# A change to a kernel

A Trainium2 kernel in raw Bass. Each change is traced through the code before it is run; then its result is given, and at the end why.

## The inputs

From the reference program:

~~~python
D_MODEL = 1024
BATCH = 1
SEQ = 512
DEPTH = 2
EPS = 1e-6
BLOCK = 128
MLA_HEADS = 8
MLA_Q_LORA = 256
MLA_KV_LORA = 128
MLA_NOPE = 64
MLA_ROPE = 32
MLA_V = 64
ROPE_BASE = 10000.0
DIL_HEADS = 8
DIL_HEAD_DIM = 64
DIL_PATTERNS = ((128, 1), (512, 4), (2048, 16))
SWA_Q_HEADS = 16
SWA_KV_HEADS = 2
SWA_HEAD_DIM = 64
SWA_WINDOW = 128
D_FF = -(-8 * D_MODEL // (3 * 256)) * 256
N_EVEN = (DEPTH + 1) // 2
N_ODD = DEPTH // 2
MIX_IN_A = MLA_Q_LORA + MLA_KV_LORA + MLA_ROPE
MIX_IN_B = 3 * DIL_HEADS * DIL_HEAD_DIM
MIX_IN = MIX_IN_A + MIX_IN_B
MIX_OUT = MLA_HEADS * MLA_V + DIL_HEADS * DIL_HEAD_DIM
MLA_QK = MLA_NOPE + MLA_ROPE
SWA_QKV = (SWA_Q_HEADS + 2 * SWA_KV_HEADS) * SWA_HEAD_DIM
SWA_OUT = SWA_Q_HEADS * SWA_HEAD_DIM
N_A = DEPTH // 2
N_B = DEPTH - N_A
GLA_HEADS = 4
GLA_DK = (D_MODEL // 2) // GLA_HEADS
GLA_DV = D_MODEL // GLA_HEADS
GLA_GATE_RANK = 16
GLA_TAU = 16.0
GLA_CHUNK = 64
GLA_SPLITS = list(np.cumsum(GLA_COLS)[:-1].tolist())
DIFF_HEADS = 8
def setup_inputs(seed=0):
    out = dict(first_inputs(seed))
    for name, value in second_inputs(seed + 1).items():
        if name != "x":
            out[name + "_2"] = value
    return out
def setup_inputs(seed=0):
    import zlib
    import numpy as np
    out = dict(_drawn_inputs(seed))
    spreads = {}
    factors = {'e_q_norm': 5.362,
     'e_kv_norm': 3.152,
     'a_head_norm_2': 5.027,
     'kv_norm_2': 6.968,
     'k_norm_2': 8.0,
     'b_norm_2': 8.0,
     'b_q_norm_2': 8.0,
     'b_head_norm_2': 7.574}
    for name, (base, spread) in spreads.items():
        noise = np.random.default_rng([zlib.crc32(name.encode()), seed]).standard_normal(out[name].shape)
        drawn = base * np.exp(spread * noise) if base else spread * noise
        out[name] = __import__('jax').numpy.asarray(drawn.astype(out[name].dtype))
    for name, factor in factors.items():
        out[name] = (out[name] * factor).astype(out[name].dtype)
    return out
~~~

## The kernel

This version passes the check below. Parts that the changes do not touch are left out, as marked.

~~~python
from contextlib import ExitStack
import numpy as np
import concourse.bass as bass
from concourse import mybir
F32 = mybir.dt.float32
F32R = mybir.dt.float32r
U32 = mybir.dt.uint32
ACT = mybir.ActivationFunctionType
ALU = mybir.AluOpType
P = 128
TOK = 512
TB = TOK // P
# ... lines 13 to 27 left out
GAINS = {}
_at = 0
for _name, _n in (("attn0", 8), ("attn1", 8), ("ffn0", 8), ("ffn1", 8), ("final", 8), ("e_q", 2),
                  ("e_kv", 1), ("a", 8), ("a_head", 2), ("kv", 8), ("k", 1), ("b", 8), ("q", 1),
                  ("b_head", 1), ("mlp0", 8), ("mlp1", 8), ("b_gate", 4), ("sinks", 16)):
    GAINS[_name] = _at
    _at += _n
NGAINS = _at
# ... lines 36 to 66 left out
def _build(nc, dram, ctx):
# ... lines 68 to 71 left out
        st = make(chunks, *args)
# ... lines 73 to 113 left out
    gains = sb("gains", [P, NGAINS])
# ... lines 115 to 161 left out
    (g_b, g_q0, g_q1, g_k0, g_k1, g_v0, g_v1, g_g0, g_g1, g_tmp0, g_tmp1, g_e0, g_e1,
     g_ks0, g_ks1, g_qs0, g_qs1, g_at, g_masks, g_cum0, g_cum1, g_r1, g_hroot), _ = area("gla", [
# ... lines 164 to 172 left out
    g_qe, g_kt, g_ktt, g_s, g_y = sq[:, 0, :], sq[:, 1, :], sq[:, 2, :], sq[:, 3, 0:256], xf
# ... lines 174 to 184 left out
    ps = ctx.enter_context(nc.psum_tensor("ps", [P, 8, TOK], F32))
# ... lines 186 to 275 left out
    norm_sems = sems("norm", "squared summed totaled logged rstd scaled rounded split")
# ... lines 277 to 286 left out
    class Norm:
        def __init__(self, nt, src, outs, root):
            n = nt * len(outs)
            self.s = marks(norm_sems, dict(squared=nt, summed=nt, totaled=0, logged=1, rstd=1, scaled=n,
# ... lines 291 to 293 left out
    def norm_act(act, N, ready):
# ... lines 295 to 297 left out
        for t in range(N.nt):
            act.activation(sq[:, t % 4, :], N.src(t), ACT.Square).then_inc(s["squared"].sem, 1)
# ... lines 300 to 310 left out
    def norm_dve(dve, N):
# ... lines 312 to 316 left out
        def scale(m):
# ... lines 318 to 320 left out
            dve.scalar_tensor_tensor(out=xf[:, m % 2, :], in0=N.src(t), scalar=gains[:, g + t:g + t + 1],
# ... lines 322 to 329 left out
    def norm_pe(pe, N):
        s = N.s
        for t in range(N.nt):
            wait_for(pe, s["squared"], t + 1)
            pe.matmul(ps[:, N.bank, :], ones[:, :], sq[:, t % 4, :], start=(t == 0),
                      stop=(t == N.nt - 1)).then_inc(s["summed"].sem, 1)
    class Fold:
        def __init__(self, after, hi, lo, weight, inner=None, more=False, turn=False):
# ... lines 338 to 340 left out
            self.s = marks(norm_sems, dict(rounded=2 * KD if more else KD, split=2 * KD if more else KD,
                                           squared=k * steps, summed=k * (KD - 1), totaled=k, logged=k,
# ... lines 343 to 350 left out
    def gain(name):
        return lambda t: gains[:, GAINS[name] + t:GAINS[name] + t + 1]
# ... lines 353 to 358 left out
    def fold_act(act, F, n):
# ... lines 360 to 363 left out
        if F.inner:
            if n >= 2:
                wait_for(act, s["summed"], 2 * n - 2)
            act.activation(sq[:, 0 if n else 2, :], h[:, n, :], ACT.Square).then_inc(s["squared"].sem, 1)
            act.activation(sq[:, 1 if n else 3, :], h[:, n, :], ACT.Square, scale=F.inner(n))\
               .then_inc(s["squared"].sem, 1)
# ... lines 370 to 372 left out
        act.activation(sq[:, 0:R.nt, :] if n else sq[:, 2:2 + R.nt, :], h[:, n * R.nt:(n + 1) * R.nt, :],
                       ACT.Square).then_inc(s["squared"].sem, 1)
    def fold_dve(dve, F, n):
# ... lines 376 to 379 left out
        if F.inner:
            for j in range(2 if n else 0):
                wait_for(dve, s["squared"], 2 * n + j + 1)
# ... lines 383 to 386 left out
        wait_for(dve, s["squared"], n + 1)
# ... lines 388 to 400 left out
    def input_square(act, F, t):
        if t >= 4:
            wait_for(act, F.s["summed"], t - 3)
        act.activation(sq[:, SQUARE_AT[t], :], h[:, t, :], ACT.Square).then_inc(F.s["squared"].sem, 1)
# ... lines 405 to 407 left out
    def input_sum(dve, F, t):
        wait_for(dve, F.s["squared"], t + 1)
# ... lines 410 to 474 left out
        def __init__(self, st, kt, nt, xs, ready, before=0, prev=None, flip=0):
# ... lines 476 to 719 left out
        A.kind, A.st, A.pairs, A.scale, A.first_out = kind, st, pairs, scale, first_out
# ... lines 721 to 767 left out
        def tile(bank, w_h, w_l, col, x, ks, n=KD):
# ... lines 769 to 1040 left out
    def att_dve(dve, pairs, R):
        def neg_sinks(A, p):
            g = GAINS["sinks"] + 2 * p
            dve.tensor_scalar(A.neg[p % 2][:, :], gains[:, g:g + 2], -1.0, None, ALU.mult).then_inc(sinks_ready, 1)
# ... lines 1045 to 1205 left out
    G = sems("gla", "tables z_taken pre_made biased absed exped1 logged combined scanned q_made "
             "q_taken k_taken v0_made v_taken g_taken cum_taken diff e ks qs products merged zeroed "
             "eb qe dlast elast kt_made kt_turned ktt_taken upd_made state out_made squared summed "
             "gated hlogged hrstd hy hy2 rounded split sum_made sum_high sum_low")
# ... lines 1210 to 1212 left out
    Q2, K2, V2, G2, CUM2 = (g_q0, g_q1), (g_k0, g_k1), (g_v0, g_v1), (g_g0, g_g1), (g_cum0, g_cum1)
# ... lines 1214 to 1280 left out
        for hd in range(4):
# ... lines 1282 to 1286 left out
    def gla_gate_act(act):
# ... lines 1288 to 1293 left out
        for hd in range(4):
            act.wait_ge(G["pre_made"], hd + 1)
            g = GAINS["b_gate"] + hd
            act.activation(sq[:, hd, :], ps[:, 4 + hd, :], ACT.Identity, bias=gains[:, g:g + 1])\
# ... lines 1298 to 1324 left out
        for hd in range(4):
# ... lines 1326 to 1342 left out
    def gla_values(act, hd, j):
# ... lines 1344 to 1349 left out
        wait_past(act, G["out_made"], 4 * (hd - 1))
# ... lines 1351 to 1353 left out
    def gla_gates(dve, hd, js=range(2)):
        for j in js:
            dve.wait_ge(w_used, st_gla.base + 4 * hd + 3 + j)
            wait_past(dve, G["hy2"], 2 * (hd - 1))
            dve.tensor_tensor(G2[hd % 2][:, j, :], ps[:, j, :], rstd[:, :], ALU.mult).then_inc(G["g_taken"], 1)
# ... lines 1359 to 1374 left out
    def gla_pe(pe):
        def step(hd, st, nx, prev):
# ... lines 1377 to 1415 left out
            wait_past(pe, G["hy"], 2 * hd)
            for t in range(TB):
                if t > 0:
                    pe.wait_ge(G["state"], 3 * hd + t)
                for dv in range(2):
                    o = ps[:, 6 + dv, t * P:(t + 1) * P]
                    last = pe.matmul(o, V2[st][:, t, dv * P:(dv + 1) * P], g_at[:, t * P:(t + 1) * P],
                                     start=True, stop=(t == 0))
                    if t > 0:
                        last = pe.matmul(o, g_s[:, dv * P:(dv + 1) * P], g_qe[:, t * P:(t + 1) * P],
                                         start=False, stop=True)
                last.then_inc(G["out_made"], 1)
# ... lines 1428 to 1446 left out
        def sums(hd):
            for dv in range(2):
                pe.wait_ge(G["squared"], 2 * hd + dv + 1)
                pe.matmul(ps[:, 4, :], ones[:, :], g_y[:, dv, :], start=(dv == 0), stop=(dv == 1))\
# ... lines 1451 to 1454 left out
    def gla_act(act):
        def square(hd):
            act.wait_ge(G["out_made"], 4 * hd + 4)
            wait_past(act, G["split"], 2 * hd)
            for dv in range(2):
                act.activation(g_y[:, dv, :], ps[:, 6 + dv, :], ACT.Square).then_inc(G["squared"], 1)
        def root(hd):
            act.wait_ge(G["summed"], 2 * hd + 2)
            act.activation(g_hroot[:, :], ps[:, 4, :], ACT.Ln, bias=eps[:, 0:1], scale=1.0 / 256)\
               .then_inc(G["hlogged"], 1)
            act.wait_ge(G["hlogged"], hd + 1)
            act.activation(g_hroot[:, :], g_hroot[:, :], ACT.Exp, scale=-0.5).then_inc(G["hrstd"], 1)
        def rounded(hd):
            for dv in range(2):
                act.wait_ge(G["hy2"], 2 * hd + dv + 1)
                act.activation(oh[:, 2 * hd + dv, :], g_y[:, dv, :], ACT.Copy).then_inc(G["rounded"], 1)
        def high_part(hd):
            act.wait_ge(G["sum_made"], hd + 1)
            act.activation(xfr[:, 1, :], g_y[:, 0, :], ACT.Copy).then_inc(G["sum_high"], 1)
# ... lines 1474 to 1477 left out
        def step(hd, st, nx, prev):
# ... lines 1479 to 1489 left out
                if prev:
                    if lv == 0:
                        square(prev[0])
                    elif lv == 1 and hd == 1:
                        high_part(prev[0])
                    elif lv == (3 if hd == 1 else 2):
                        if not nx:
                            round_weights(act, st_gla.base + 4 * hd + 4)
                        root(prev[0])
                    elif lv == (4 if hd == 1 else 3):
                        rounded(prev[0])
                if nx and nx[0] < LAST:
                    if lv == 5:
                        gla_values(act, nx[0], 0)
                if lv == (1 if nx else 5):
                    round_weights(act, st_gla.base + 4 * hd + 5)
                elif lv == 4 and nx:
                    round_weights(act, st_gla.base + 4 * hd + 6)
                elif lv == 6 and nx and nx[0] < LAST:
                    round_weights(act, st_gla.base + 4 * hd + 7)
            act.wait_ge(G["ks"], NL * (hd + 1) - 1)
            act.wait_ge(G["qs"], NL * (hd + 1) - 1)
            act.activation(E[1][:, :], CUM2[st][:, :], ACT.Exp, scale=1.0 / GLA_TAU).then_inc(G["eb"], 1)
            act.wait_ge(G["dlast"], hd + 1)
            act.activation(TMP[1][:, :], TMP[1][:, :], ACT.Exp, scale=1.0 / GLA_TAU).then_inc(G["elast"], 1)
            if nx and nx[0] == LAST:
                gla_values(act, nx[0], 0)
                round_weights(act, st_gla.base + 4 * hd + 7)
            act.wait_ge(G["kt_turned"], hd + 1)
            wait_past(act, G["upd_made"], 3 * hd)
            act.activation(g_ktt[:, :], ps[:, 4, :], ACT.Copy).then_inc(G["ktt_taken"], 1)
            if nx and nx[0] < LAST:
                gla_values(act, nx[0], 1)
            act.wait_ge(G["g_taken"], 2 * hd + 2)
            act.activation(G2[st][:, :, :], G2[st][:, :, :], ACT.Silu).then_inc(G["gated"], 1)
            log_exp(act)
            if nx and nx[0] == LAST:
                gla_values(act, nx[0], 1)
            else:
                round_weights(act, st_gla.base + 4 * hd + (8 if nx else 6))
        attention_steps(4, lambda *a: None, step, tail)
    def gla_dve(dve):
        def merge(hd, n):
            dve.wait_ge(G["products"], NP * hd + n + 1)
            wait_past(dve, G["merged"], NP * hd + n)
            if n == 0:
                wait_past(dve, G["out_made"], 4 * hd)
            m = n - 1 if n else NL
            stand_alone(dve.copy_predicated(
                g_at[:, :].rearrange("p (a b) -> p a b", a=TB),
                g_masks[:, m:m + 1, :].broadcast_to([P, TB, P]),
                ps[:, 2 + n % 2, :].rearrange("p (a b) -> p a b", a=TB))).then_inc(G["merged"], 1)
        def add_squares(hd):
            dve.wait_ge(G["squared"], 2 * hd + 2)
            dve.tensor_tensor(g_y[:, 0, :], g_y[:, 0, :], g_y[:, 1, :], ALU.add).then_inc(G["sum_made"], 1)
        def low_part(hd):
            dve.wait_ge(G["sum_high"], hd + 1)
            dve.tensor_tensor(xfr[:, 0, :], g_y[:, 0, :], xfr[:, 1, :].bitcast(F32), ALU.subtract)\
               .then_inc(G["sum_low"], 1)
        def scale(hd):
            dve.wait_ge(G["hrstd"], hd + 1)
            for dv in range(2):
                scale_half(hd, dv)
            for dv in range(2):
                gate_half(hd, dv)
        def split(hd):
            for dv in range(2):
                split_half(hd, dv)
        def scale_half(hd, dv):
            g = GAINS["a_head"] + dv
            dve.scalar_tensor_tensor(out=g_y[:, dv, :], in0=ps[:, 6 + dv, :], scalar=gains[:, g:g + 1],
                                     in1=g_hroot[:, :], op0=ALU.mult, op1=ALU.mult).then_inc(G["hy"], 1)
        def gate_half(hd, dv):
            dve.wait_ge(G["gated"], hd + 1)
            dve.wait_ge(G["hy"], 2 * hd + dv + 1)
            dve.tensor_tensor(g_y[:, dv, :], g_y[:, dv, :], G2[hd % 2][:, dv, :], ALU.mult)\
               .then_inc(G["hy2"], 1)
        def split_half(hd, dv):
            dve.wait_ge(G["rounded"], 2 * hd + dv + 1)
            to = oh[:, 2 * hd + dv, :]
# ... lines 1570 to 1582 stand in the diff
            dve.wait_ge(G["k_taken"], hd + 1)
            for lv, s_ in enumerate(LEVELS):
                n = NL * hd + lv
                dve.wait_ge(G["e"], 2 * n + 2)
                dve.wait_ge(G["q_taken"], hd + 1)
                if lv >= 2:
                    dve.wait_ge(G["products"], NP * hd + lv)
                e = bview(E[lv % 2][:, :], s_)
                dve.tensor_tensor(bview(KS[lv % 2][:, :], s_)[:, :, 0:s_], bview(K2[st][:, :], s_)[:, :, 0:s_],
                                  e[:, :, 0:s_], ALU.mult).then_inc(G["ks"], 1)
                dve.tensor_tensor(bview(QS[lv % 2][:, :], s_)[:, :, s_:2 * s_],
                                  bview(Q2[st][:, :], s_)[:, :, s_:2 * s_], e[:, :, s_:2 * s_],
                                  ALU.mult).then_inc(G["qs"], 1)
                if lv + 2 < NL:
                    gla_diff(dve, hd, lv + 2)
                elif lv + 2 == NL:
                    b4 = CUM2[st][:, :].rearrange("p (a b) -> p a b", a=TB)
                    last4 = b4[:, :, P - 1:P].broadcast_to([P, TB, P])
                    dve.tensor_tensor(TMP[1][:, :].rearrange("p (a b) -> p a b", a=TB), last4, b4,
                                      ALU.subtract).then_inc(G["dlast"], 1)
                if lv == 2 and not nx:
                    split_weights(dve, st_gla.base + 4 * hd + 4)
                merge(hd, lv)
                if lv == (2 if nx else 6):
                    split_weights(dve, st_gla.base + 4 * hd + 5)
                elif lv == 5 and nx:
                    split_weights(dve, st_gla.base + 4 * hd + 6)
                if hd == LAST and lv in (2, 3):
                    gla_gates(dve, LAST, (lv - 2,))
                if hd == 1:
                    if lv == 0:
                        add_squares(prev[0])
                    elif lv == 1:
                        low_part(prev[0])
                    elif lv == 3:
                        scale(prev[0])
                    elif lv == 4:
                        split(prev[0])
                elif prev:
                    if lv == 2:
                        scale(prev[0])
                    elif lv == 3:
                        split(prev[0])
                if nx and lv == 1:
                    gla_query(dve, nx[0])
                if nx and lv == 3:
                    gla_key(dve, nx[0])
                if lv in (0, 4) and 3 * hd + lv // 4 < KD:
                    final_dve(dve, 3 * hd + lv // 4)
            dve.wait_ge(G["elast"], hd + 1)
            dve.tensor_tensor(g_kt[:, :], K2[st][:, :], TMP[1][:, :], ALU.mult).then_inc(G["kt_made"], 1)
            dve.wait_ge(G["eb"], hd + 1)
            dve.tensor_tensor(g_qe[:, :], Q2[st][:, :], E[1][:, :], ALU.mult).then_inc(G["qe"], 1)
            merge(hd, NL)
            if nx:
                gla_begin(dve, nx[0])
                split_weights(dve, st_gla.base + 4 * hd + 7)
            for t in range(TB - 1):
                if t == 2 and 3 * hd + 2 < KD:
                    final_dve(dve, 3 * hd + 2)
                dve.wait_ge(G["upd_made"], 3 * hd + t + 1)
                dve.wait_ge(G["out_made"], 4 * hd + t + 1)
                if t == 0:
                    dve.tensor_copy(g_s[:, :], ps[:, 5, 0:256]).then_inc(G["state"], 1)
                else:
                    dve.wait_ge(G["state"], 3 * hd + t)
                    dve.scalar_tensor_tensor(out=g_s[:, :], in0=g_s[:, :],
                                             scalar=E[1][:, t * P + P - 1:t * P + P], in1=ps[:, 5, 0:256],
                                             op0=ALU.mult, op1=ALU.add).then_inc(G["state"], 1)
            if nx:
                if nx[0] < LAST:
                    split_weights(dve, st_gla.base + 4 * hd + 8)
                    gla_gates(dve, nx[0])
            else:
                split_weights(dve, st_gla.base + 4 * hd + 6)
        attention_steps(4, lambda *a: None, step, tail)
    L = sems("lam", "loaded dots exped made")
    F = sems("diff", "blocks_rounded q_high q_low k_high k_low v_staged v_placed q_made raw_staged squared sums_made logged rooted q_staged k_staged "
             "scored masked exped inverted p_scaled normed turned pt_copied pv_done o_taken")
    H = sems("hn", "high low squared summed logged rooted scaled rounded split")
# ... lines 1663 to 1676 left out
    def lambda_dve(dve):
# ... lines 1678 to 1691 left out
        dve.tensor_scalar(lam[:, 5:6], gains[:, GAINS["b_head"]:GAINS["b_head"] + 1], 1.0 - LAMBDA_INIT,
# ... lines 1693 to 1723 left out
    def diff_pe(pe):
# ... lines 1725 to 1741 left out
        def sums(p, which):
            pe.wait_ge(F["blocks_rounded"], 1)
            pe.wait_ge(F["raw_staged"], 2 * p + which + 1)
            if which and not key_split(p):
                pe.wait_ge(F["squared"], 2 * p + 2)
# ... lines 1747 to 1849 left out
    def diff_act(act):
        def square(p, which):
# ... lines 1852 to 1855 left out
            act.activation(sq[:, which, :], f_raw[:, which, :], ACT.Square).then_inc(F["squared"], 1)
            if which and not key_split(p):
                return
            act.wait_ge(F["squared"], 2 * p + which + 1)
# ... lines 1860 to 1893 left out
        def output_square(p):
            act.wait_ge(F["sums_made"], clip(2 * p + 6, 2 * NHD))
            wait_past(act, H["summed"], p)
            act.activation(sq[:, 0, :], ps[:, O_BANK, :], ACT.Square).then_inc(H["squared"], 1)
            act.wait_ge(H["squared"], p + 1)
# ... lines 1899 to 1972 left out
    def diff_dve(dve):
        def raw(p, which):
# ... lines 1975 to 1979 left out
            wait_past(dve, F["squared"], 2 * p - 1 + which)
# ... lines 1981 to 1992 left out
        def normed(p, st, which):
            to, g, nm = ((FQ[st], "q", "q_staged"), (FK[st], "k", "k_staged"))[which]
            dve.wait_ge(F["rooted"], 2 * p + which + 1)
            dve.scalar_tensor_tensor(out=to[:, :], in0=f_raw[:, which, :],
                                     scalar=gains[:, GAINS[g]:GAINS[g] + 1],
# ... lines 1998 to 2027 left out
        def head_scale(p):
            dve.wait_ge(H["rooted"], p + 1)
            dve.wait_ge(H["squared"], p + 1)
# ... lines 2031 to 2104 left out
    n_cq = Norm(2, lambda t: lraw[:, t, :], [(e_cqh, e_cql, GAINS["e_q"])], e_q1[:, 0, :])
    n_ck = Norm(1, lambda t: lraw[:, 2 + t, :], [(e_ckh, e_ckl, GAINS["e_kv"])], e_q1[:, 0, :])
# ... lines 2107 to 2119 left out
    def _(sp):
# ... lines 2121 to 2130 left out
        sp.dma_start(gains[:, :], dram["gains"]).then_inc(gains_loaded, 16)
# ... lines 2132 to 2216 left out
    def _(dve):
# ... lines 2218 to 2220 left out
        dve.tensor_tensor(fin_a, gains[:, GAINS["final"]:GAINS["final"] + KD], gains[:, GAINS["a"]:GAINS["a"] + KD],
# ... lines 2222 to 2272 left out
    for hd in range(8):
# ... lines 2274 to 2280 left out
        for hd in (pair, pair + 8):
# ... lines 2282 to 2294 left out
def lay_out(v):
# ... lines 2296 to 2305 left out
        for hd in (2 * pr, 2 * pr + 1):
# ... lines 2307 to 2351 left out
    both = np.concatenate([a["b_w_q_2"][0], a["w_kv_2"]], axis=1)
# ... lines 2353 to 2362 left out
    parts = {
# ... lines 2364 to 2366 left out
        "a_head": tiles(a["a_head_norm_2"][0]), "kv": tiles(a["kv_norm_2"]), "k": twice(a["k_norm_2"]),
# ... lines 2368 to 2371 left out
    arrays["gains"] = np.ascontiguousarray(np.concatenate([parts[n] for n in GAINS], axis=1))
# ... lines 2373 to 2385 left out
~~~

## The check

Each version is built for the chip and then run in the instruction-level simulator with its race detector on. The run must end, and the outputs must be finite and agree with the reference within bounds. A version can fail by a data race, a semaphore race, a deadlock, NaN or inf, wrong values, a read of memory that it has not written, or a refusal by the build. The simulator fills memory that was never written with NaN and refuses most reads of bytes that still belong to an earlier tile.

## Change 1, to the kernel above

~~~diff
--- before.py
+++ after.py
@@ -1570,13 +1570,18 @@
             dve.tensor_tensor(ol[:, 2 * hd + dv, :], g_y[:, dv, :], to.bitcast(F32), ALU.subtract)\
                .then_inc(G["split"], 1)
         def tail(hd, st):
+            dve.wait_ge(G["out_made"], 4 * hd + 4)
+            dve.wait_ge(G["gated"], hd + 1)
+            for dv in range(2):
+                g = GAINS["a_head"] + dv
+                dve.scalar_tensor_tensor(out=G2[st][:, dv, :], in0=ps[:, 6 + dv, :], scalar=gains[:, g:g + 1],
+                                         in1=G2[st][:, dv, :], op0=ALU.mult, op1=ALU.mult).then_inc(G["hy"], 1)
             dve.wait_ge(G["hrstd"], hd + 1)
-            scale_half(hd, 0)
-            gate_half(hd, 0)
-            scale_half(hd, 1)
-            split_half(hd, 0)
-            gate_half(hd, 1)
-            split_half(hd, 1)
+            for dv in range(2):
+                dve.wait_ge(G["hy"], 2 * hd + dv + 1)
+                dve.tensor_tensor(g_y[:, dv, :], G2[st][:, dv, :], g_hroot[:, :], ALU.mult).then_inc(G["hy2"], 1)
+            for dv in range(2):
+                split_half(hd, dv)
         def step(hd, st, nx, prev):
             if hd == 0:
                 dve.wait_ge(G["q_taken"], 1)
~~~

### Trace

1. The diff has one hunk, the body of `tail(hd, st)` on the vector queue.
- Added waits: `G["out_made"]` at 4*hd+4 and `G["gated"]` at hd+1.
- Added loop: two `scalar_tensor_tensor` reading PSUM banks 6 and 7, a `gains` column and `G2[st]`, writing `G2[st]` in place, each adding one to `G["hy"]`.
- Kept: the wait on `G["hrstd"]`, now after the PSUM reads.
- Replaced: `scale_half` and `gate_half` by two `tensor_tensor` of `G2[st]` and `g_hroot` into `g_y`, each adding one to `G["hy2"]`.
- Reordered: both `split_half` calls come last.

2. Which heads pass through here? `attention_steps(4, ...)` drives `step(hd, st, nx, prev)`. Heads 0, 1 and 2 are finished as `prev[0]` inside the next step, through `scale` and `split`. The tail is left with head 3. The body of `attention_steps` is left out, but the head 3 arithmetic fits the counters. For hd = 3 the waits are `out_made` 16, `gated` 4, `hrstd` 4, `hy` 7 and 8, `rounded` 7 and 8.

3. First added wait: is `out_made` 16 reachable and sufficient for the matmul writes? The matrix engine does `last.then_inc(G["out_made"], 1)` once per t, four per head, so 16 comes after t = 3 of head 3. The increment is attached to the last matmul of the pair dv = 0, 1, and matmuls complete in program order by the Trainium skill's TensorE page. Banks 6 and 7 are therefore fully written. The write-to-read edge holds.

4. Second added wait: does `gated` 4 cover `G2`? The scalar queue runs `act.activation(G2[st][:, :, :], G2[st][:, :, :], ACT.Silu).then_inc(G["gated"], 1)` in step 3, after `g_taken` 8. So both halves of `G2[1]` are written under that name before the vector queue reads them. In `gla_act` the Silu stands inside `step`, before the tail, and nothing printed makes it depend on the vector tail. No cycle arises there.

5. Are the operands of the added `scalar_tensor_tensor` legal? in0 is `ps[:, 6 + dv, :]`, [128, 512] in PSUM. in1 is `G2[st][:, dv, :]`, of the shape `gla_gates` writes from `ps[:, j, :]`. The scalar is [P, 1]. There is one PSUM tensor input and one SBUF tensor input, so the rule of at most one PSUM tensor holds, and all operands start at partition 0. Output equals in1 with the same pattern, element for element, and the PSUM operand rules out the 2-port modes that upset overlapping operands. The following `tensor_tensor` has two SBUF inputs in the same quadrant. All are legal.

6. Does the algebra survive? Before: (o · gain · rstd) · silu. After: (o · gain · silu) · rstd. The factors are the same, with gain column `GAINS["a_head"] + dv`, and only fp32 rounding order differs. No value is missing.

7. Are the counts intact? `hy` gains two per head: 6 after heads 0 to 2, then 7 and 8. The loop waits `dve.wait_ge(G["hy"], 2 * hd + dv + 1)`, that is 7 for dv = 0 and 8 for dv = 1. Each covers the matching in-place write of `G2`; by the vector page its DRAIN alone does not make a read-after-write safe. `hy2` rises 6, 7, 8; `rounded` on the scalar queue waits 7 and 8; `split_half` waits `rounded` 7 and 8. All increments of `hy` come from one queue. No semaphore race appears.

8. Can the new `g_y` write hit readers? The matrix engine's `sums(3)` reads `g_y` and increments `summed`. `root` waits `summed` at 2*hd+2 = 8, then Ln and Exp raise `hrstd`. The `g_y` writes stand after `hrstd` 4, so both squares have been consumed. `split_half` reads `g_y` after `rounded`, which itself follows `hy2`. That buffer is ordered.

9. What about banks 6 and 7 themselves? The old tail waited `G["hrstd"]` before `scale_half`, so it inherited the chain `squared` → `summed` → `hlogged` → `hrstd`. The scalar engine's reads of those banks are
`act.activation(g_y[:, dv, :], ps[:, 6 + dv, :], ACT.Square).then_inc(G["squared"], 1)`, behind `act.wait_ge(G["out_made"], 4 * hd + 4)`.
The moved vector reads now stand before the `hrstd` wait. Is anything left that places them after the squares?

10. Run head 3. The scalar side of the tail is in left-out lines, but head 3 needs `square(3)`, since `hrstd` 4 depends on it and heads 0 to 2 are squared only as `prev[0]`. Its guards are `out_made` 16 and `split` past 2*hd = 6; the latter concerns head 2's halves. The vector side has `out_made` 16 and `gated` 4. `gated` 4 is incremented before `square(3)` on the scalar queue, so it says nothing about the square. The vector reads do not wait on `squared`; the scalar square does not wait on `hy` 7 or 8.

11. So both engines are released by the same sixteenth `out_made`: the scalar engine reads bank 6 then 7, 512 columns on all partitions, and the vector engine reads bank 6 then 7 over the same columns and partitions. Both are reads, so is that harmless? The Trainium skill's PSUM page says no: any two different engines on one bank and quadrant at once raise `PSUM_COLLISION`, with ScalarE-read against VectorE-read named explicitly, and colliding reads return wrong data. Nothing printed orders the pair in either direction.

12. Could queue contents keep them apart by chance? After Silu the scalar queue has `log_exp` and `round_weights(act, st_gla.base + 4 * hd + 6)`; the vector queue has state updates and `split_weights`. Those are timing facts, not order edges, and the Square and the gain product sit at matching places behind one semaphore value.

13. Does raising `hy` early free the banks too soon? In the printed code the matrix engine waits on `hy` in `wait_past(pe, G["hy"], 2 * hd)`, which for heads up to 3 needs only 6. The next users of banks 6 and 7 are in left-out lines and add no finding. `g_hroot` is now read up to `hy2` rather than `hy`; its next writer, if any, is not printed.

14. Weighing: values, counts, operands and `G2` dependencies close. The finding is the unordered pair on banks 6 and 7 between the scalar `Square` and the vector `scalar_tensor_tensor`, opened by moving the PSUM read above the `hrstd` wait. The doubt is whether the detector counts two reads as a bank conflict. The forecast is that it reports a PSUM bank conflict.

Verdict before the run: it fails with a data race (chance of passing: 30 in 100).

### Result

The version failed with a data race.

~~~text
PsumBankConflict: PSUM bank conflict (core 0): DVE READ(ps) and the earlier Activation READ(ps) both use PSUM bank 6, partitions 0-31, and nothing orders them: the earlier instruction is Activation instruction #739 and engine DVE is only synchronized with Activation instructions through #738.
Prior Instruction I-13794 : ACT Activation wait:S[gla_split]>=6 out=[dt.float32@scaled_xf_51_set:[[1024, 128], [1, 512]]] in=[dt.float32@ps_set+3072:[[4096, 128], [1, 512]], 0, 1, 0] func=ActivationFunctionType.Square  update:S[gla_squared]++1
Current Instruction I-16991 : DVE TensorScalarPtr wait:S[gla_gated]>=4 out=[dt.float32@gla_g1_114_set:[[1024, 128], [1, 512]]] in=[dt.float32@ps_set+3072:[[4096, 128], [1, 512]], dt.float32@gains_set+51:[[108, 128], [1, 1]], dt.float32@gla_g1_114_set:[[1024, 128], [1, 512]]] op0=AluOpType.mult reverse0=False op1=AluOpType.mult reverse1=False apply_transpose=False is_tensor_scalar_addr=False is_scalar_tensor_tensor=True is_tensor_tensor_scan=False negate_second_output=False  update:S[gla_hy]++1
~~~

## Trying a fix

Step 11 already found this fault. Offset `ps_set+3072` is bank 6 (6 * 512). The `Square` under `gla_split` >= 6 and the product of `gains_set+51` (`a_head`, dv = 0) with `gla_g1` lack an edge; bank 7 needs the same one, so `squared` 8 is awaited.

~~~diff
--- before.py
+++ after.py
@@ -1572,4 +1572,5 @@
         def tail(hd, st):
             dve.wait_ge(G["out_made"], 4 * hd + 4)
+            dve.wait_ge(G["squared"], 2 * hd + 2)
             dve.wait_ge(G["gated"], hd + 1)
             for dv in range(2):
~~~

For head 3, `squared` 8 follows both scalar reads, so banks 6 and 7 are free of them. The squares need only `out_made` 16 and `split` 6, neither raised by this tail, so no cycle arises. The gain product still precedes `hrstd`. The remaining risk is a left-out user of `g_hroot` or bank 4 that took `hy` 8 as proof that the root was finished; that keeps the chance below certainty. Chance of passing: 84 in 100.

The patched version passed the check.

The run confirms the missing edge and finds no second fault, nor any from the left-out users the forecast guessed at; the patched version was not run on a chip. The patch cures the fault. It gives up one overlap: the bank 6 product needs `squared` 7, yet waits for 8. The `out_made` wait is now implied. "The gain product still precedes `hrstd`" holds only for the wait in the vector queue; no edge puts the product before that increment.

## Why change 1 failed

The deciding rule is on the Trainium skill's PSUM page: two engines may not access one bank and quadrant at once, ScalarE read with VectorE read included. A chip whose reads overlap would be harmed (not run). Before the change, the `hrstd` wait stood before `scale_half`, and `hrstd` follows both squares through `summed` and `hlogged`.

The trace in hindsight. The forecast was right, and by the true cause. Steps 9 to 11 decided it, and they hold. The message settles step 14's doubt, whether the detector counts two reads as a conflict. Step 2 rested on the left-out body of `attention_steps`, and step 10 inferred the head 3 `square` call from left-out scalar lines; the wait on `gla_split` in the message bears that out. The next users of the banks in step 13 stay unprinted; the failing run stopped before it could test them, and the patched version passed with them in place.

To carry over. When a PSUM read is moved above a wait, list every other engine's reads of that bank and quadrant that the wait ordered, not only the writes, and check that a remaining or added edge still orders each against the moved read.
